# A change to a kernel

A Trainium2 kernel in Tile for eight cores. Each change is traced through the code before it is run; then its result is given, and at the end why.

## The inputs

From the reference program:

~~~python
D_MODEL = 2048
BATCH = 1
SEQ = 256
DEPTH = 1
MIX_WIDTH = D_MODEL
DN_WIDTH = MIX_WIDTH // 2
DN_HEAD_DIM = 128
DN_HEADS = DN_WIDTH // DN_HEAD_DIM
POOL_WIDTH = MIX_WIDTH - DN_WIDTH
POOL_WINDOWS = (2, 4, 8, 16)
POOL_GROUPS = len(POOL_WINDOWS)
POOL_GROUP_DIM = POOL_WIDTH // POOL_GROUPS
SHORT_CONV = 4
CHUNK = 64
D_FF = 5632
FFN_CONV = 3
EPS = 1e-6
IN_WIDTH = 4 * DN_WIDTH + 2 * DN_HEADS + POOL_WIDTH
kernel_name = "hybrid_gdn_pool_convffn"
_drawn_inputs = setup_float32
def setup_float32(seed: int = 0) -> dict:
    key = jax.random.key(0)
    ks = jax.random.split(key, 17)
    nrm = lambda k, shape, s: jax.random.normal(k, shape, dtype=jnp.float32) * s
    L = DEPTH
    dt = jnp.exp(jax.random.uniform(ks[5], (L, DN_HEADS), minval=math.log(1e-3), maxval=math.log(0.1)))
    return {
        "x": nrm(ks[0], (BATCH, SEQ, D_MODEL), 1.0),
        "norm1_w": 1.0 + nrm(ks[1], (L, D_MODEL), 0.02),
        "w_in": nrm(ks[2], (L, D_MODEL, IN_WIDTH), D_MODEL ** -0.5),
        "conv_qkv_w": nrm(ks[3], (L, SHORT_CONV, 3 * DN_WIDTH), SHORT_CONV ** -0.5),
        "a_log": jnp.log(jax.random.uniform(ks[4], (L, DN_HEADS), minval=1.0, maxval=16.0)),
        "dt_bias": dt + jnp.log(-jnp.expm1(-dt)),
        "out_norm_w": 1.0 + nrm(ks[6], (L, DN_HEAD_DIM), 0.02),
        "pool_w": nrm(ks[7], (L, POOL_GROUPS, POOL_GROUP_DIM, POOL_GROUP_DIM), POOL_GROUP_DIM ** -0.5),
        "pool_scale": 1.0 + nrm(ks[8], (L, POOL_WIDTH), 0.02),
        "w_out": nrm(ks[9], (L, MIX_WIDTH, D_MODEL), MIX_WIDTH ** -0.5),
        "norm2_w": 1.0 + nrm(ks[10], (L, D_MODEL), 0.02),
        "w_up": nrm(ks[11], (L, D_MODEL, 2 * D_FF), D_MODEL ** -0.5),
        "conv_ffn_w": nrm(ks[12], (L, FFN_CONV, 2 * D_FF), FFN_CONV ** -0.5),
        "conv_ffn_b": nrm(ks[13], (L, 2 * D_FF), 0.01),
        "w_down": nrm(ks[14], (L, D_FF, D_MODEL), D_FF ** -0.5),
        "final_norm_w": 1.0 + nrm(ks[15], (D_MODEL,), 0.02),
    }
def setup_float32(seed=0):
    import zlib
    import numpy as np
    out = dict(_drawn_inputs(seed))
    spreads = {}
    factors = {'norm1_w': 3.317,
     'out_norm_w': 24.589,
     'pool_scale': 20.493,
     'norm2_w': 13.902,
     'conv_ffn_b': 27.463,
     'final_norm_w': 7.525}
    for name, (base, spread) in spreads.items():
        noise = np.random.default_rng([zlib.crc32(name.encode()), seed]).standard_normal(out[name].shape)
        drawn = base * np.exp(spread * noise) if base else spread * noise
        out[name] = __import__('jax').numpy.asarray(drawn.astype(out[name].dtype))
    for name, factor in factors.items():
        out[name] = (out[name] * factor).astype(out[name].dtype)
    return out
def setup_inputs():
    return {k: jnp.asarray(v).astype(jnp.bfloat16) for k, v in setup_float32(0).items()}
~~~

## The kernel

This version passes the check below. Parts that the changes do not touch are left out, as marked.

~~~python
from contextlib import ExitStack
import ml_dtypes
import numpy as np
import concourse.bass as bass
from concourse import mybir
BF = mybir.dt.bfloat16
F32 = mybir.dt.float32
I32 = mybir.dt.int32
AF = mybir.ActivationFunctionType
OP = mybir.AluOpType
MUL, ADD, SUB = OP.mult, OP.add, OP.subtract
GRP = [list(range(8))]
EPS = 1e-6
# ... lines 14 to 30 left out
def kernel(tc, ins, outs):
# ... lines 32 to 36 left out
    ds = bass.ds
# ... lines 38 to 40 left out
    wk = es.enter_context(tc.sbuf_pool(name="wk", bufs=2))
# ... lines 42 to 47 left out
    def acc(shape, dt=F32):
        return pa.tile(shape, dt, name="acc", tag="acc")
    def gps(shape, dt=F32):
        return pg.tile(shape, dt, name="gps", tag="gps")
    def hold(dma, after):
        tc.add_manual_dep(dma.ins, after.ins.name,
                          mybir.DependencyInfo(mybir.DependencyClass.Sync, mybir.DependencyReason.DATA), reason="DMA turn")
    HS = [slice(0, 128), slice(128, 256)]
    R2 = range(2)
    mm, dve, act, pool = nc.tensor.matmul, nc.vector, nc.scalar, nc.gpsimd
    x, w_in = ins["x"], ins["w_in"]
    wr = w_in[0].rearrange("(k p) c -> p k c", p=128)
    idb = sb.tile([128, 128], BF, name="idb")
# ... lines 61 to 66 left out
    neg_t, neg_s = negs[:, 0, :], negs[:, 1, :]
# ... lines 68 to 90 left out
    for i in R2:
        pool.affine_select(out=upf[:, i, :], in_=upf[:, i, :], compare_op=OP.is_ge, fill=0.0, base=0, pattern=[[1, 128]], channel_multiplier=-1)
    fcw, fcb = ins["conv_ffn_w"][0], ins["conv_ffn_b"]
    tiny = [(prmB[0:2, :], ins["norm2_w"][0, ds(pid * 256, 256)].rearrange("(k p) -> k p", p=128)),
            (prmB[2:4, :], ins["pool_scale"][0, ds(grp * 256, 256)].rearrange("(k p) -> k p", p=128))]
    for gi in R2:
        tiny += [(prmB[4 + 15 * gi:19 + 15 * gi, :], fcw[:, ds(pid * 704 + 5632 * gi, 640)].rearrange("j (r c) -> j r c", c=128)),
                 (prmB[34:37, 64 * gi:64 * gi + 64], fcw[:, ds(pid * 704 + 5632 * gi + 640, 64)]),
                 (prmB[37 + 5 * gi:42 + 5 * gi, :], fcb[0, ds(pid * 704 + 5632 * gi, 640)].rearrange("(r c) -> r c", c=128)),
                 (prmB[47:48, 64 * gi:64 * gi + 64], fcb[0:1, ds(pid * 704 + 5632 * gi + 640, 64)])]
    def load_tiny():
        if tiny:
            o_, i_ = tiny.pop(0)
# ... lines 104 to 106 left out
    w_all = fr.tile([128, 4, 16, 128], BF, name="w_all")
    for kk in range(4):
        nc.sync.dma_start(out=w_all[:, 1, 4 * kk:4 * kk + 4, :], in_=wr[:, 4 * kk:4 * kk + 4, ds(1024 + pid * 128, 128)])
    cb = fr.tile([128, 3 * 128], BF, name="cb")
    nc.sync.dma_start(out=cb[:], in_=cb_d[:, :])
    def load_w(t):
        for kk in range(2):
            nc.sync.dma_start(out=w_all[:, t, 8 * kk:8 * kk + 8, :], in_=wr[:, 8 * kk:8 * kk + 8, ds(1024 * t + pid * 128, 128)])
# ... lines 115 to 117 left out
    w_u = fr.tile([128, 16, 256], BF, name="w_u")
    for kk in range(2):
        nc.sync.dma_start(out=w_u[:, 8 * kk:8 * kk + 8, :], in_=wr[:, 8 * kk:8 * kk + 8, ds(4112 + grp * 256, 256)])
        load_tiny()
    pmat = fr.tile([128, 2, 128], BF, name="pmat")
    nc.sync.dma_start(out=pmat[:], in_=pw_d[ds(pid, 1)].rearrange("g p a t -> (g p) a t"))
    w_p = fr.tile([128, 2, 256], BF, name="w_p")
    nc.sync.dma_start(out=w_p[:], in_=ins["pool_w"][0, ds(grp, 1)].rearrange("g (a p) d -> p (g a) d", p=128))
    load_w(3)
    while tiny:
        load_tiny()
    onw = fr.tile([128, 128], BF, name="onw")
    nc.sync.dma_start(out=onw[:], in_=ins["out_norm_w"][0:1, :].to_broadcast([128, 128]))
    xs = fr.tile([128, 2, 256], BF, name="xs")
    nc.sync.dma_start(out=xs[:], in_=x[0, :, ds(pid * 256, 256)].rearrange("(h p) c -> p h c", p=128))
    w_o = fr.tile([128, 16, 256], BF, name="w_o")
    for kk in (1, 0):
        nc.sync.dma_start(out=w_o[:, 8 * kk:8 * kk + 8, :],
                          in_=ins["w_out"][0, 1024 * kk:1024 * kk + 1024, ds(pid * 256, 256)].rearrange("(k p) c -> p k c", p=128))
    wu = sb.tile([128, 16, 1408], BF, name="wu")
    wur = ins["w_up"][0].rearrange("(k p) c -> p k c", p=128)
    wu_dma = []
    for lo, n in ((0, 256), (256, 256), (512, 192)):
        for gi in R2:
            for kk in range(4):
                wu_dma.append(nc.sync.dma_start(out=wu[:, 4 * kk:4 * kk + 4, 704 * gi + lo:704 * gi + lo + n],
                                                in_=wur[:, 4 * kk:4 * kk + 4, ds(5632 * gi + pid * 704 + lo, n)]))
    wd = sb.tile([128, 8, 5, 256], BF, name="wd")
    wdr = ins["w_down"][0]
    wd_dma = []
    for s in range(5):
        for a in R2:
            wd_dma.append(nc.sync.dma_start(
                out=wd[:, 4 * a:4 * a + 4, s, :],
                in_=wdr.rearrange("(r f) c -> f r c", r=8)[128 * s:128 * s + 128, 4 * a:4 * a + 4, ds(pid * 256, 256)]))
    wd5 = sb.tile([128, 4, 256], BF, name="wd5")
    for r in range(8):
        nc.sync.dma_start(out=wd5[16 * r:16 * r + 16, :, :],
                          in_=wdr[704 * r + 640:704 * r + 704, ds(pid * 256, 256)].rearrange("(j p) c -> p j c", p=16))
    fnw = sb.tile([128, 256], BF, name="fnw")
    nc.sync.dma_start(out=fnw[:], in_=ins["final_norm_w"][ds(pid * 256, 256)].unsqueeze(0).to_broadcast([128, 256]))
# ... lines 159 to 163 left out
    onesb = sb.tile([128, 128], BF, name="onesb")
    onesf = sb.tile([128, 128], F32, name="onesf")
    dummy = sb.tile([128, 1], F32, name="dummy")
    idf = sb.tile([128, 128], F32, name="idf")
    lvl = [cb[:, 128 * i:128 * i + 128] for i in range(3)]
    pc = fr.tile([128, 28], F32, name="pc")
    n1c = pc[:, 0:16]
    diag = fr.tile([128, 8, 128], BF, name="diag")
    eh2 = [sb.tile([128, 16, 128], BF, name=f"eh2{h}") for h in R2]
    ess = [sb.tile([8, 128], F32, name=f"ess{h}") for h in R2]
    ead = [fr.tile([128, 8, 128], BF, name=f"ead{h}") for h in R2]
    eap = fr.tile([128, 8, 256], BF, name="eap")
    ss1 = fr.tile([128, 2], F32, name="ss1")
    rstd1 = fr.tile([128, 2], F32, name="rstd1")
    xT = fr.tile([128, 16, 256], BF, name="xT")
    r1bc = fr.tile([128, 256], F32, name="r1bc")
    cols = sb.tile([128, 12, 2], F32, name="cols")
    _b, g, t0, _t, gc, ngc, ktl, egc, t1, rb, bl, e0 = (cols[:, i, :] for i in range(12))
    adf = fr.tile([128, 2], F32, name="adf")
    raw = fr.tile([128, 3, 260], BF, name="raw")
    s2 = fr.tile([128, 3, 256], BF, name="s2")
    sq_, sk_, sv_ = (s2[:, t, :] for t in range(3))
    ssq = fr.tile([128, 2, 2], F32, name="ssq")
    D = [fr.tile([128, 128], F32, name=f"D{h}") for h in R2]
    DT = [fr.tile([128, 128], F32, name=f"DT{h}") for h in R2]
    cvq = fr.tile([128, 256], F32, name="cvq")
    egrow = fr.tile([128, 128], F32, name="egrow")
    gb = [fr.tile([128, 128], F32, name=f"gb{h}") for h in R2]
    pcb = sb.tile([128, 48], F32, name="pcb")
# ... lines 193 to 197 left out
    dve.memset(epsc, EPS)
    dve.memset(phalf2[:], 0.5)
    dve.memset(epsrow[:], 4 * EPS)
    dve.memset(onesb[:], 1.0)
# ... lines 202 to 204 left out
    pp = gps([128, 16], BF)
    nc.tensor.transpose(pp[:], nrm1[:], idb[0:16, 0:16])
    dve.tensor_copy(n1c, pp[:])
    dve.tensor_copy(idf[:], idb[:])
    def transpose_x(h, kk):
        pt = (gps if kk % 2 else acc)([128, 4, 128], BF)
        for k in range(4):
            nc.tensor.transpose(pt[:, k, :], x_sb[:, h, (kk * 4 + k) * 128:(kk * 4 + k + 1) * 128], idb[:])
        dve.tensor_tensor(out=xT[:, kk * 4:kk * 4 + 4, HS[h]], in0=pt[:],
                          in1=n1c[:, kk * 4:kk * 4 + 4].unsqueeze(2).to_broadcast([128, 4, 128]), op=MUL)
    def square_x(h):
        act.activation(eh2[h][:].rearrange("p k t -> p (k t)"), x_sb[:, h, :], AF.Square, accum_out=ss1[:, h:h + 1])
    def warm(n):
        p = gps([128, 128])
        for i in range(n):
            mm(p[:], idb[:], idb[:], start=(i == 0), stop=(i == n - 1))
# ... lines 221 to 227 stand in the diff
        for k in range(16):
            mm(pb[:].rearrange("p t h -> p (t h)"), xT[:, k, HS[h]], w_ba[:, k, :], start=(k == 0), stop=(k == 15))
        pbs.append(pb)
    square_x(0)
    square_x(1)
    for h in R2:
        for kk in range(4):
            transpose_x(h, kk)
            if (h, kk) == (1, 2):
                dve.tensor_scalar(ss1[:], ss1[:], 1.0 / 2048, EPS, op0=MUL, op1=ADD)
        if h == 0:
            warm(2)
    pool.tensor_tensor(out=rstd1[:], in0=ss1[:], in1=mhalf2, op=OP.pow)
    pt_ = gps([128, 12], BF)
    nc.tensor.transpose(pt_[:], taps[:], idb[0:12, 0:12])
    logits(0)
    logits(1)
    pk = [acc([128, 128]) for _ in R2]
    def proj_k(h, lo, hi):
# ... lines 247 to 259 stand in the diff
        dg = wk.tile([128, 128], F32, name="dg")
        dve.tensor_scalar(dg[:], idf[:], rstd1[:, h:h + 1], None, op0=MUL)
        dgs.append(dg)
    for h in R2:
        dve.tensor_scalar(bl[:, h:h + 1], pbs[h][:, 0, ds(vpid, 1)], rstd1[:, h:h + 1], None, op0=MUL)
    nbeta = cols[:, 3, :]
    proj_k(0, 0, 8)
    rps = gps([128, 256])
    for h in R2:
        mm(rps[:, HS[h]], onesf[:], dgs[h][:], start=True, stop=True)
    act.activation(g, e0, AF.Ln, bias=onec)
    dve.tensor_copy(r1bc[:], rps[:])
    proj_k(0, 8, 16)
    proj_k(1, 0, 6)
    act.activation(t0, bl, AF.Tanh, scale=0.5)
    dve.scalar_tensor_tensor(g, t1, 0.0, g, op0=OP.max, op1=ADD)
    dve.tensor_scalar(g, g, adf[:, 0:1], -1.0, op0=MUL, op1=MUL)
    dve.tensor_tensor(out=raw[:, 1, 3:131], in0=pk[0][:], in1=r1bc[:, HS[0]], op=MUL)
    dve.tensor_scalar(gb[0][:], onesf[:], g[:, 0:1], None, op0=MUL)
    dve.tensor_scalar(nbeta, t0, 1.0, -0.5, op0=ADD, op1=MUL)
    pgc_ = []
    def cumsum():
# ... lines 282 to 292 stand in the diff
        mm(p[:], upf[:, 0, :], gb[h][:], start=False, stop=False)
        mm(p[:], idb[:], neg_s, start=False, stop=True)
        act.activation(D[h][:], p[:], AF.Exp)
# ... lines 296 to 305 stand in the diff
    def conv_q():
        c = cvq
        pool.tensor_scalar(c[:], raw[:, 0, 0:256], pc[:, 16:17], 0.0, op0=MUL, op1=ADD)
        for j in range(1, 4):
            tp = wk.tile([128, 256], F32, name="tapq")
            pool.tensor_scalar(tp[:], raw[:, 0, j:j + 256], pc[:, 16 + j:17 + j], 0.0, op0=MUL, op1=ADD)
            pool.tensor_tensor(out=c[:], in0=c[:], in1=tp[:], op=ADD)
    def conv_v():
        cur["cv"] = acc([128, 256])
        for j in range(4):
            mm(cur["cv"][:], diag[:, 4 + j, :], raw[:, 2, j:j + 256], start=(j == 0), stop=(j == 3))
    def silu2(t, sl, p):
        n = sl.stop - sl.start
# ... lines 319 to 332 stand in the diff
    rk = fr.tile([128, 2], F32, name="rk")
    def inverse(h):
        pq = gps([128, 128])
        conv_k(h, pq[:])
# ... lines 337 to 343 stand in the diff
        dve.tensor_tensor(out=sq[:], in0=sk_[:, HS[h]], in1=sk_[:, HS[h]], op=MUL)
        pss = gps([128, 1])
        mm(pss[:], epsrow[:], onesf[0:1, 0:1], start=True, stop=False)
        mm(pss[:], sq[:], onesb[:, 0:1], start=False, stop=True)
        dve.tensor_scalar(D[h][:], D[h][:], nbeta[:, h:h + 1], None, op0=MUL)
# ... lines 349 to 355 stand in the diff
        dve.tensor_tensor(out=P[:], in0=M[:], in1=lvl[0], op=MUL)
        dve.tensor_tensor(out=PT[:], in0=p[:], in1=lvl[0], op=MUL)
        dve.tensor_tensor(out=T[:], in0=P[:], in1=idb[:], op=ADD)
        Mo = [None] * 3
# ... lines 360 to 366 stand in the diff
        P2, P2T, Q2T = w_("P2", h), w_("P2T", h), w_("Q2T", h)
# ... lines 368 to 388 stand in the diff
            mm(pA[:], Tt[:], Mo[i][:], start=True, stop=True)
            N, NT, NI = w_("N", h), w_("NT", h), w_("NI", h)
# ... lines 391 to 404 stand in the diff
            if i < 2:
                pA = gps([128, 128])
                mm(pA[:], N2[:], Y[:], start=True, stop=True)
                T = w_("T", h)
# ... lines 409 to 415 stand in the diff
    QT = [fr.tile([128, 128], BF, name=f"QT{h}") for h in R2]
    ktm = fr.tile([128, 128], BF, name="ktm")
    qg = fr.tile([128, 128], BF, name="qg")
    gate = fr.tile([128, 2, 128], BF, name="gate")
    uT = fr.tile([128, 2, 144], BF, name="uT")
    yA = fr.tile([128, 256], BF, name="yA")
    yB = fr.tile([16, 256], BF, name="yB")
    opT = fr.tile([128, 2, 128], BF, name="opT")
    woff, vwoff = (tpid % 2) * 112, (vpid % 2) * 112
    cur = {}
    def pj(t, lo, hi):
        if lo == 0:
            cur[t] = acc([128, 256])
        for k in range(lo, hi):
            mm(cur[t][:], w_all[:, t, k, :], xT[:, k, :], start=(k == 0), stop=(k == 15))
# ... lines 431 to 483 stand in the diff
        pool.tensor_tensor(out=rb, in0=rk[:], in1=phalf2[:], op=OP.pow)
    def mk_rb2():
# ... lines 486 to 500 stand in the diff
    po, osc = [None, None], [None, None]
    odT = [fr.tile([128, 128], BF, name=f"odT{h}") for h in R2]
    def mk_wv(h):
        p = gps([128, 128])
        mm(p[:], TT[h][:], (rhsB if h else vb[0])[:], start=True, stop=True)
        dve.tensor_copy(wv[h][:], p[:])
    def mk_po(h):
        po[h] = gps([128, 128])
        if h == 1:
            mm(po[h][:], qg[:], S1[:], start=True, stop=False)
        mm(po[h][:], QT[h][:], wv[h][:], start=(h == 0), stop=True)
        oj = wk.tile([128, 128], BF, name="oj")
        osc[h] = wk.tile([128, 4], F32, name="osc")
        act.activation(oj[:], po[h][:], AF.Square, accum_out=osc[h][:, 0:1])
    def mk_s1():
        p = gps([128, 128])
        mm(p[:], ktm[:], wv[0][:], start=True, stop=True)
        dve.tensor_copy(S1[:], p[:])
    def mk_rhs():
        p = gps([128, 128])
        mm(p[:], sk_[:, HS[1]], S1[:], start=True, stop=True)
        dve.scalar_tensor_tensor(rhsB[:], p[:], nege[:, 1:2], vb[1][:], op0=MUL, op1=ADD)
    def nrm_o(h):
        dve.tensor_scalar(osc[h][:, 1:2], osc[h][:, 0:1], 1.0 / 128, epsq[:, h:h + 1], op0=MUL, op1=ADD)
        pool.tensor_tensor(out=osc[h][:, 2:3], in0=osc[h][:, 1:2], in1=mhalf, op=OP.pow)
    def mk_od(h):
        od = wk.tile([128, 128], BF, name="od")
        dve.scalar_tensor_tensor(od[:], po[h][:], osc[h][:, 2:3], gate[:, h, :], op0=MUL, op1=MUL)
        p = gps([128, 128], BF)
        nc.tensor.transpose(p[:], od[:], idb[:])
        return act.copy(odT[h][:], p[:])
    pend = []
    def send(cc, i, every, mine, pat):
        pend.append((i, every, cc.remote_dma_broadcast_einops(every, mine, remote_sem=cc.sems[i], repeat=pat)))
    def recv(cc, i):
        es_ = [e for e in pend if e[0] == i]
        if es_:
# ... lines 538 to 543 stand in the diff
    e2 = [eh2[h][:].rearrange("p (r m) t -> p r m t", m=2) for h in R2]
    with tc.collective(replica_groups=GRP, shared_outs=[eap[:], ead[0][:], ead[1][:], ess[0][:], e2[0], ess[1][:], e2[1]], sems=7) as cc:
        iA, iB = inverse(0), inverse(1)
        next(iA)
# ... lines 548 to 593 stand in the diff
        nrm_o(1)
        wps = {}
        def w_out_pre(h):
            wps[h] = [acc([128, 128]) for _ in R2]
            for m in R2:
                mm(wps[h][m][:], xs[:, h, HS[m]], idb[:], start=True, stop=False)
            if h == 0:
                recv(cc, 0)
            for m in R2:
                for r in range(8):
                    mm(wps[h][m][:], w_o[:, 8 + r, HS[m]], eap[:, 2 * (r // 2) + h, HS[r % 2]], start=False, stop=False)
        def w_out_half(h):
            h2s = wk.tile([128, 2, 128], BF, name="h2s")
            x2q = wk.tile([128, 2, 128], BF, name="x2q")
            ps_ = wps[h]
            recv(cc, 1 + h)
            for m in R2:
                for r in range(8):
                    mm(ps_[m][:], w_o[:, r, HS[m]], ead[h][:, r, :], start=False, stop=(r == 7))
                act.activation(x2q[:, m, :], ps_[m][:], AF.Square)
                last = dve.tensor_scalar(h2s[:, m, :], ps_[m][:], pcb[:, m:m + 1], None, op0=MUL)
            ps = gps([1, 128])
            for m in R2:
                mm(ps[:], onesb[:, 0:1], x2q[:, m, :], start=(m == 0), stop=(m == 1))
            ssr = wk.tile([1, 128], F32, name="ssr")
            dve.tensor_copy(ssr[:], ps[:])
# ... lines 620 to 627 stand in the diff
            mm(pb[:], ess[h][:], onesf[0:8, 0:1], start=True, stop=True)
            sc = nsc[h] = wk.tile([128, 2], F32, name="sc")
            dve.tensor_scalar(sc[:, 0:1], pb[:], 1.0 / 2048, EPS, op0=MUL, op1=ADD)
            pool.tensor_tensor(out=sc[:, 1:2], in0=sc[:, 0:1], in1=mhalf, op=OP.pow)
            nsc[h] = wk.tile([128, 128], F32, name="dg")
            dve.tensor_scalar(nsc[h][:], idf[:], sc[:, 1:2], None, op0=MUL)
        def norm2_b(h):
            pr = gps([128, 128])
            mm(pr[:], onesf[:], nsc[h][:], start=True, stop=True)
            act.copy(rbc[h][:], pr[:])
# ... lines 638 to 677 stand in the diff
        if i < 10:
            g_, r_ = divmod(i, 5)
            tap = [4 + 15 * g_ + 5 * j + r_ for j in range(3)]
            b_ = 37 + 5 * g_ + r_
        else:
            tap, b_ = [34, 35, 36], 47
        c0 = fw.tile([128, 128], F32, name="c0")
        c1 = fw.tile([128, 128], F32, name="c1")
        c2 = fw.tile([128, 128], BF, name="c2", tag=f"c2_{i}", bufs=1)
        act.activation(c0[:], ub[:, i, o:o + 128], AF.Identity, scale=pcb[:, tap[2]:tap[2] + 1], bias=pcb[:, b_:b_ + 1])
        dve.scalar_tensor_tensor(c1[:], ub[:, i, o - 1:o + 127], pcb[:, tap[1]:tap[1] + 1], c0[:], op0=MUL, op1=ADD)
        dve.scalar_tensor_tensor(c2[:], ub[:, i, o - 2:o + 126], pcb[:, tap[0]:tap[0] + 1], c1[:], op0=MUL, op1=ADD)
        return c2
    def up_tile(h, i):
        return up_ev(h, i, up_mm(h, i))
    glus = {}
    def glu(s, h, cg, cv):
        sg = fw.tile([128, 128], BF, name="sg")
        if s < 5:
            act.activation(sg[:], cg[:], AF.Silu)
            glus[s, h] = dve.tensor_tensor(out=actp[s][:, HS[h]], in0=sg[:], in1=cv[:], op=MUL)
        else:
            act.activation(sg[64:128, :], cg[0:64, :], AF.Silu)
            dve.tensor_tensor(out=actp[s][64:128, HS[h]], in0=sg[64:128, :], in1=cg[64:128, :], op=MUL)
    order = tc.manual_schedule(engines={ET.PE, ET.Pool})
    order.__enter__()
    outs_act = [e[:] for e in eact] + [eact5[:]]
    with tc.collective(replica_groups=GRP, shared_outs=outs_act, sems=6) as cc:
# ... lines 706 to 719 stand in the diff
                    norm2_b(1)
                    cg = [up_ev(1, 0, p0), up_tile(1, 1)]
                else:
                    cg = [up_tile(h, s) for s in ss if s < 5]
                for j, s in enumerate(ss):
                    if s == 5:
                        cg.append(up_tile(h, 10))
                        sqrt_in = cg[1]
                    cv = up_tile(h, 5 + s) if s < 5 else None
                    glu(s, h, cg[j], cv)
                    if s == 1 and h == 0:
                        norm2_a(1)
                        residual()
                    if h == 1:
                        if s < 5:
                            send(cc, s, eact[s][:], actp[s][:], FW)
                        else:
                            for jj in range(4):
                                send(cc, s, eact5[:, jj, :], actp[s][64 + 16 * jj:80 + 16 * jj, :], "R p f -> S (R p) f")
            if ss[0] == 2:
                recv(cc, 0)
                recv(cc, 1)
        for s in range(2, 6):
            recv(cc, s)
    act.activation(dummy[:], sqrt_in[:, 0:1], AF.Sqrt, scale=0.0, bias=onec)
    CP = [[(0, 256)], [(0, 128), (128, 256)]]
    osb = [bk.tile([128, 8, 256], BF, name=f"osb{h}") for h in R2]
    ssf = [wk.tile([128, 2], F32, name=f"ssf{h}") for h in R2]
    sst = [wk.tile([128, 3], F32, name=f"sst{h}") for h in R2]
    def down(h, ci, lo_s, hi_s):
# ... lines 750 to 766 stand in the diff
            dve.tensor_copy(fin[:, n:n + 1].bitcast(F32), ssf[h][:, 0:1])
        send(cc, slot, efin[h][:, :, lo // 2:hi // 2 + last], fin[:], FW)
    def store(h):
        st = sst[h]
        dve.reduce_sum(st[:, 0:1], efin[h][:, :, 128:129].bitcast(F32).rearrange("p r o -> p (r o)"), axis=mybir.AxisListType.X)
        act.activation(st[:, 1:2], st[:, 0:1], AF.Sqrt, scale=1.0 / 2048, bias=epsc)
# ... lines 773 to 780 stand in the diff
        down(1, 0, 0, 4)
        down(0, 0, 4, 6)
        finish(0, 0, cc, 0)
        down(1, 0, 4, 6)
        finish(1, 0, cc, 1)
        down(1, 1, 0, 6)
        recv(cc, 0)
        store(0)
        finish(1, 1, cc, 2)
        recv(cc, 1)
        recv(cc, 2)
# ... lines 792 to 794 left out
~~~

## The check

Each version is built for the chip and then run in the instruction-level simulator with its race detector on. The run must end, and the outputs must be finite and agree with the reference within bounds. A version can fail by a data race, a semaphore race, a deadlock, NaN or inf, wrong values, a read of memory that it has not written, or a refusal by the build. The simulator fills memory that was never written with NaN and refuses most reads of bytes that still belong to an earlier tile. Tile gives a tile its slot at its first write; tiles of one tag take their slots in the order in which the code first writes them, while other ready work may be reordered; a deadlock over slots is found when the kernel is built.

## Change 1, to the kernel above

~~~diff
--- before.py
+++ after.py
@@ -221,7 +221,10 @@
     def mk_diag(i, t):
         for j in range(4):
             c = 16 + 4 * t + j
-            pool.tensor_scalar(diag[:, i + j, :], idb[:], pc[:, c:c + 1], 0.0, op0=MUL, op1=ADD)
+            if t == 1:
+                act.activation(diag[:, i + j, :], idb[:], AF.Copy, scale=pc[:, c:c + 1])
+            else:
+                pool.tensor_scalar(diag[:, i + j, :], idb[:], pc[:, c:c + 1], 0.0, op0=MUL, op1=ADD)
     pbs = []
     def logits(h):
         pb = gps([128, 2, 8])
@@ -247,13 +250,13 @@
         for k in range(lo, hi):
             mm(pk[h][:], w_all[:, 1, k, :], xT[:, k, HS[h]], start=(k == 0), stop=(k == 15))
     dve.tensor_copy(pc[:, 16:28], pt_[:])
+    mk_diag(0, 1)
     dve.tensor_copy(adf[:], adt[:])
     for h in R2:
         dve.tensor_scalar(t1[:, h:h + 1], pbs[h][:, 1, ds(vpid, 1)], rstd1[:, h:h + 1], adf[:, 1:2], op0=MUL, op1=ADD)
     dve.scalar_tensor_tensor(t0, t1, -1.0, t1, op0=MUL, op1=OP.min)
     pool.tensor_tensor(out=e0, in0=ebase2, in1=t0, op=OP.pow)
     pool.tensor_tensor(out=adf[:, 0:1], in0=cst[:, 3:4], in1=adf[:, 0:1], op=OP.pow)
-    mk_diag(0, 1)
     mk_diag(4, 2)
     dgs = []
     for h in R2:
@@ -282,11 +285,13 @@
         pgc = gps([128, 2, 2])
         mm(pgc[:, 0, :], upf[:, 0, :], g, start=True, stop=True)
         mm(pgc[:, 1, :], onesf[:], g, start=True, stop=True)
-        dve.tensor_copy(gc, pgc[:, 0, :])
-        dve.tensor_scalar(ngc, pgc[:, 0, :], -1.0, None, op0=MUL)
-        dve.tensor_tensor(out=ktl, in0=pgc[:, 1, :], in1=gc, op=SUB)
-        act.activation(ktl, ktl, AF.Exp)
-        act.activation(egc, gc, AF.Exp)
+        def post():
+            dve.tensor_copy(gc, pgc[:, 0, :])
+            dve.tensor_scalar(ngc, pgc[:, 0, :], -1.0, None, op0=MUL)
+            dve.tensor_tensor(out=ktl, in0=pgc[:, 1, :], in1=gc, op=SUB)
+            act.activation(egc, gc, AF.Exp)
+            act.activation(ktl, ktl, AF.Exp)
+        return post
     def decay(h):
         p = gps([128, 128])
         mm(p[:], gb[h][:], upf[:, 1, :], start=True, stop=False)
@@ -296,10 +301,12 @@
     def decay_t(h):
         p = gps([128, 128])
         mm(p[:], gb[h][:], upf[:, 0, :], start=True, stop=True)
-        if h == 1:
-            act.activation(egrow[:], p[:], AF.Exp)
-        dve.tensor_tensor(out=DT[h][:], in0=p[:], in1=neg_t, op=ADD)
-        act.activation(DT[h][:], DT[h][:], AF.Exp, bias=ngc[:, h:h + 1])
+        def post():
+            if h == 1:
+                act.activation(egrow[:], p[:], AF.Exp)
+            dve.tensor_tensor(out=DT[h][:], in0=p[:], in1=neg_t, op=ADD)
+            return lambda: act.activation(DT[h][:], DT[h][:], AF.Exp, bias=ngc[:, h:h + 1])
+        return post
     def conv_k(h, p):
         for j in range(4):
             mm(p, diag[:, j, :], raw[:, 1, 128 * h + j:128 * h + j + 128], start=(j == 0), stop=(j == 3))
@@ -319,14 +326,15 @@
         th = wk.tile([128, 256], F32, name="th")
         act.activation(th[:, 0:n], p, AF.Tanh, scale=0.5)
         dve.scalar_tensor_tensor(s2[:, t, sl], th[:, 0:n], 1.0, p, op0=ADD, op1=MUL)
-    def sumsq(t, hs):
+    def sumsq_q():
         sq = wk.tile([128, 256], BF, name="sq")
-        lo, hi = 128 * hs[0], 128 * hs[-1] + 128
-        dve.tensor_tensor(out=sq[:, lo:hi], in0=s2[:, t, lo:hi], in1=s2[:, t, lo:hi], op=MUL)
-        pss = gps([128, 2])
-        for h in hs:
-            mm(pss[:, h:h + 1], sq[:, HS[h]], onesb[:, 0:1], start=True, stop=True)
-        dve.tensor_scalar(ssq[:, t, hs[0]:hs[-1] + 1], pss[:, hs[0]:hs[-1] + 1], 4 * EPS, None, op0=ADD)
+        dve.tensor_tensor(out=sq[:], in0=s2[:, 0, :], in1=s2[:, 0, :], op=MUL)
+        def post():
+            pss = gps([128, 2])
+            for h in R2:
+                mm(pss[:, h:h + 1], sq[:, HS[h]], onesb[:, 0:1], start=True, stop=True)
+            return lambda: dve.tensor_scalar(epsq[:], pss[:], 4 * EPS, 128 * EPS, op0=ADD, op1=MUL)
+        return post
     def w_(nm, h, dt=BF):
         return wk.tile([128, 128], dt, name=nm, tag=f"{nm}{h}")
     TT = [None, None]
@@ -337,7 +345,7 @@
         silu2(1, HS[h], pq[:])
         if h == 0:
             decay(0)
-        yield
+        yield 1
         p = gps([128, 128])
         mm(p[:], sk_[:, HS[h]], sk_[:, HS[h]], start=True, stop=True)
         sq = wk.tile([128, 128], BF, name="sqk")
@@ -349,7 +357,7 @@
         dve.reciprocal(rk[:, h:h + 1], pss[:])
         M = w_("M", h)
         dve.scalar_tensor_tensor(M[:], p[:], rk[:, h:h + 1], D[h][:], op0=MUL, op1=MUL)
-        yield
+        yield 1
         p = gps([128, 128], BF)
         nc.tensor.transpose(p[:], M[:], idb[:])
         P, PT, T = w_("P", h), w_("PT", h), w_("T", h)
@@ -360,7 +368,7 @@
         for i in (1, 2):
             Mo[i] = fr.tile([128, 128], BF, name=f"Mo{h}{i}")
             pool.tensor_tensor(out=Mo[i][:], in0=M[:], in1=lvl[i], op=MUL)
-        yield
+        yield 1
         pA, pB = gps([128, 128]), gps([128, 128])
         mm(pB[:], P[:], PT[:], start=True, stop=True)
         mm(pA[:], PT[:], P[:], start=True, stop=True)
@@ -368,21 +376,21 @@
         act.copy(P2T[:], pB[:])
         dve.tensor_tensor(out=Q2T[:], in0=pB[:], in1=idb[:], op=ADD)
         act.copy(P2[:], pA[:])
-        yield
+        yield 1
         pA, pB = gps([128, 128]), gps([128, 128])
         mm(pA[:], Q2T[:], T[:], start=True, stop=True)
         mm(pB[:], P2[:], P2T[:], start=True, stop=True)
         T2, Q4T = w_("T2", h), w_("Q4T", h)
         act.copy(T2[:], pA[:])
         dve.tensor_tensor(out=Q4T[:], in0=pB[:], in1=idb[:], op=ADD)
-        yield
+        yield 1
         pA, pB = gps([128, 128]), gps([128, 128])
         mm(pA[:], Q4T[:], T2[:], start=True, stop=True)
         mm(pB[:], T2[:], Q4T[:], start=True, stop=True)
         T, Tt = w_("T", h), w_("Tt", h)
         act.copy(T[:], pA[:])
         dve.tensor_copy(Tt[:], pB[:])
-        yield
+        yield 1
         for i in (1, 2):
             pA, pB = gps([128, 128]), gps([128, 128])
             mm(pB[:], Mo[i][:], Tt[:], start=True, stop=True)
@@ -391,14 +399,14 @@
             dve.tensor_tensor(out=NI[:], in0=pB[:], in1=idb[:], op=ADD)
             act.copy(NT[:], pB[:])
             act.copy(N[:], pA[:])
-            yield
+            yield 1
             pA, pB = gps([128, 128]), gps([128, 128])
             mm(pA[:], NI[:], T[:], start=True, stop=True)
             mm(pB[:], N[:], NT[:], start=True, stop=True)
             Y, N2 = w_("Y", h), w_("N2", h)
             act.copy(Y[:], pA[:])
             dve.tensor_tensor(out=N2[:], in0=pB[:], in1=idb[:], op=ADD)
-            yield
+            yield 1
             pB = gps([128, 128])
             mm(pB[:], Y[:], N2[:], start=True, stop=True)
             Tt = w_("Tt", h)
@@ -409,7 +417,7 @@
                 act.copy(T[:], pA[:])
             dve.tensor_copy(Tt[:], pB[:])
             TT[h] = Tt
-            yield
+            yield 1
     epsq = fr.tile([128, 2], F32, name="epsq")
     nege = fr.tile([128, 2], F32, name="nege")
     vb = [fr.tile([128, 128], BF, name=f"vb{h}") for h in R2]
@@ -431,53 +439,63 @@
     def pj_raw(t):
         dve.tensor_tensor(out=raw[:, t, 3:259], in0=cur[t][:], in1=r1bc[:], op=MUL)
     def pj_silu(t):
-        silu2(t, slice(0, 256), (cur["cv"] if t else cvq)[:])
+        src = (cur["cv"] if t else cvq)[:]
+        th = wk.tile([128, 256], F32, name="th")
+        act.activation(th[:], src, AF.Tanh, scale=0.5)
+        return lambda: dve.scalar_tensor_tensor(s2[:, t, :], th[:], 1.0, src, op0=ADD, op1=MUL)
     def pj_u(c, lo, hi):
         if lo == 0:
-            cur["u"] = acc([128, 144])
+            cur["u", c] = acc([128, 144])
         for k in range(lo, hi):
-            mm(cur["u"][:], w_u[:, k, 128 * c:128 * c + 128], xT[:, k, ds(woff, 144)], start=(k == 0), stop=(k == 15))
+            mm(cur["u", c][:], w_u[:, k, 128 * c:128 * c + 128], xT[:, k, ds(woff, 144)], start=(k == 0), stop=(k == 15))
     def ev_u(c):
-        dve.tensor_tensor(out=uT[:, c, :], in0=cur["u"][:], in1=r1bc[:, ds(vwoff, 144)], op=MUL)
+        dve.tensor_tensor(out=uT[:, c, :], in0=cur["u", c][:], in1=r1bc[:, ds(vwoff, 144)], op=MUL)
     def pool_mix():
         pA, pB = acc([128, 256]), gps([16, 256])
         for c in R2:
             mm(pA[:], uT[:, c, 0:128], w_p[:, c, :], start=(c == 0), stop=(c == 1))
         for c in R2:
             mm(pB[:], uT[:, c, 128:144], w_p[:, c, :], start=(c == 0), stop=(c == 1))
-        dve.tensor_copy(yA[:], pA[:])
-        act.copy(yB[:], pB[:])
+        def post():
+            dve.tensor_copy(yA[:], pA[:])
+            act.copy(yB[:], pB[:])
+        return post
     def pool_out():
         p = acc([128, 2, 128])
         for c in R2:
             mm(p[:, c, :], yA[:, 128 * c:128 * c + 128], pmat[:, 0, :], start=True, stop=False)
             mm(p[:, c, :], yB[:, 128 * c:128 * c + 128], pmat[0:16, 1, :], start=False, stop=True)
-        for c in R2:
-            dve.tensor_scalar(opT[:, c, :], p[:, c, :], pcb[:, 2 + c:3 + c], None, op0=MUL)
+        def post():
+            for c in R2:
+                dve.tensor_scalar(opT[:, c, :], p[:, c, :], pcb[:, 2 + c:3 + c], None, op0=MUL)
+            send(cc, 0, eap[:], opT[:].rearrange("p c t -> p (c t)"), FW)
+        return post
     def pj_z(h, lo, hi):
         if lo == 0:
-            cur["z"] = acc([128, 128])
+            cur["z", h] = acc([128, 128])
         for k in range(lo, hi):
-            mm(cur["z"][:], xT[:, k, HS[h]], w_all[:, 3, k, :], start=(k == 0), stop=(k == 15))
+            mm(cur["z", h][:], xT[:, k, HS[h]], w_all[:, 3, k, :], start=(k == 0), stop=(k == 15))
     def ev_z(h):
         zt = wk.tile([128, 128], F32, name="zt")
         th = wk.tile([128, 128], F32, name="thz")
-        dve.tensor_scalar(zt[:], cur["z"][:], rstd1[:, h:h + 1], 0.5, op0=MUL, op1=MUL)
+        dve.tensor_scalar(zt[:], cur["z", h][:], rstd1[:, h:h + 1], 0.5, op0=MUL, op1=MUL)
         act.activation(th[:], zt[:], AF.Tanh)
-        dve.scalar_tensor_tensor(zt[:], th[:], 1.0, zt[:], op0=ADD, op1=MUL)
-        dve.tensor_tensor(out=gate[:, h, :], in0=zt[:], in1=onw[:], op=MUL)
+        def post():
+            dve.scalar_tensor_tensor(zt[:], th[:], 1.0, zt[:], op0=ADD, op1=MUL)
+            dve.tensor_tensor(out=gate[:, h, :], in0=zt[:], in1=onw[:], op=MUL)
+        return post
     def mk_vb(h):
         p = gps([128, 128], BF)
         nc.tensor.transpose(p[:], sv_[:, HS[h]], idb[:])
-        dve.tensor_scalar(vb[h][:], p[:], rb[:, h:h + 1], None, op0=MUL)
+        return lambda: dve.tensor_scalar(vb[h][:], p[:], rb[:, h:h + 1], None, op0=MUL)
     def mk_qt(h):
         p = gps([128, 128])
         mm(p[:], sk_[:, HS[h]], sq_[:, HS[h]], start=True, stop=True)
-        dve.tensor_tensor(out=QT[h][:], in0=p[:], in1=DT[h][:], op=MUL)
+        return lambda: dve.tensor_tensor(out=QT[h][:], in0=p[:], in1=DT[h][:], op=MUL)
     def mk_ktm():
         p = gps([128, 128], BF)
         nc.tensor.transpose(p[:], sk_[:, HS[0]], idb[:])
-        dve.tensor_scalar(ktm[:], p[:], ktl[:, 0:1], None, op0=MUL)
+        return lambda: dve.tensor_scalar(ktm[:], p[:], ktl[:, 0:1], None, op0=MUL)
     def mk_qg():
         dve.tensor_tensor(out=qg[:], in0=sq_[:, HS[1]], in1=egrow[:], op=MUL)
     def mk_rb():
@@ -486,15 +504,13 @@
         dve.scalar_tensor_tensor(rb, rb, -0.5, nbeta, op0=MUL, op1=MUL)
         dve.tensor_tensor(out=nege[:], in0=rk[:], in1=nbeta, op=MUL)
         dve.tensor_tensor(out=nege[:], in0=nege[:], in1=egc, op=MUL)
-    def mk_epsq():
-        dve.tensor_scalar(epsq[:], ssq[:, 0, :], 128 * EPS, None, op0=MUL)
     def raw_k1():
         dve.tensor_tensor(out=raw[:, 1, 131:259], in0=pk[1][:], in1=r1bc[:, HS[1]], op=MUL)
         dve.tensor_scalar(gb[1][:], onesf[:], g[:, 1:2], None, op0=MUL)
     def mk_pcb():
         p = gps([128, 128], BF)
         nc.tensor.transpose(p[:], prmB[:], idb[:])
-        act.copy(pcb[:], p[:, 0:48])
+        return lambda: act.copy(pcb[:], p[:, 0:48])
     S1 = fr.tile([128, 128], BF, name="S1")
     rhsB = fr.tile([128, 128], BF, name="rhsB")
     wv = [fr.tile([128, 128], BF, name=f"wv{h}") for h in R2]
@@ -538,6 +554,17 @@
             cc.wait_inc(cc.sems[i], sum(e[2] for e in es_), acquire=[e[1] for e in es_])
         for e in es_:
             pend.remove(e)
+    def up_mm(h, i):
+        p = gps([128, 128])
+        for k in range(16):
+            if i < 10:
+                base = i * 128 if i < 5 else 704 + (i - 5) * 128
+                w = wu[:, k, base:base + 128]
+            else:
+                w = wmix[0][:, k, :]
+            mm(p[:], w, eh2[h][:, k, :], start=(k == 0), stop=(k == 15))
+        return p
+    wmix = []
     x2f = sb.tile([128, 2, 256], F32, name="x2f")
     rbc = [sb.tile([128, 128], F32, name=f"rbc{h}") for h in R2]
     FW = "R p f -> S p R f"
@@ -548,46 +575,56 @@
         proj_k(1, 6, 14)
         next(iA)
         proj_k(1, 14, 16)
+        pj(0, 0, 3)
+        next(iA)
         raw_k1()
-        pj(0, 0, 5)
-        next(iB)
-        decay(1)
-        pj(0, 5, 8)
+        pj(0, 3, 6)
         units = lambda f, t, lo, hi, c=1, w=1: [(c, (lambda k=k: f(t, k, k + w))) for k in range(lo, hi, w)]
-        fill = units(pj, 0, 8, 16) + [(1, cumsum), (0, lambda: pj_raw(0)), (0, mk_rb), (2, lambda: decay_t(0))]
-        fill += units(pj, 2, 0, 4) + [(0, conv_q), (2, lambda: decay_t(1))] + units(pj, 2, 4, 16)
-        fill += [(0, lambda: pj_raw(2))] + units(pj_u, 0, 0, 6, 1.13, 2) + [(4, conv_v)] + units(pj_u, 0, 6, 12, 1.13, 2)
-        fill += [(0, lambda: pj_silu(0)), (0, lambda: pj_silu(2))] + units(pj_u, 0, 12, 16, 1.13, 2)
-        fill += [(0, lambda: ev_u(0)), (1, lambda: sumsq(0, [0, 1])), (0, mk_rb2)] + units(pj_u, 1, 0, 8, 1.13, 2)
-        fill += [(1, lambda: mk_vb(0)), (1, lambda: mk_qt(0)), (0, mk_epsq)] + units(pj_u, 1, 8, 16, 1.13, 2)
-        fill += [(0, lambda: ev_u(1)), (1, mk_pcb), (1, mk_ktm)] + units(pj_z, 0, 0, 4, 1, 2)
-        fill += [(4, pool_mix), (1, lambda: mk_vb(1)), (0, mk_qg)] + units(pj_z, 0, 4, 12, 1, 2)
-        fill += [(2, pool_out), (0, lambda: send(cc, 0, eap[:], opT[:].rearrange("p c t -> p (c t)"), FW))] + units(pj_z, 0, 12, 16, 1, 2)
-        fill += [(0, lambda: ev_z(0)), (1, lambda: mk_qt(1))] + units(pj_z, 1, 0, 16, 1, 2) + [(0, lambda: ev_z(1))]
+        fill = units(pj, 0, 6, 8) + [(3, lambda: decay(1))] + units(pj, 0, 8, 16) + [(1, cumsum), (0, lambda: pj_raw(0)), (0, mk_rb)]
+        fill += units(pj, 2, 0, 4) + [(0, conv_q), (2, lambda: decay_t(0))] + units(pj, 2, 4, 10) + [(2, lambda: decay_t(1))] + units(pj, 2, 10, 16)
+        fill += units(pj_u, 0, 0, 2, 1.13, 2) + [(0, lambda: pj_raw(2))] + units(pj_u, 0, 2, 8, 1.13, 2) + [(4, conv_v)] + units(pj_u, 0, 8, 12, 1.13, 2)
+        fill += [(0, lambda: pj_silu(0)), (0, lambda: pj_silu(2))] + units(pj_u, 0, 12, 16, 1.13, 2) + units(pj_u, 1, 0, 2, 1.13, 2)
+        fill += [(0, lambda: ev_u(0)), (1, sumsq_q), (0, mk_rb2)] + units(pj_u, 1, 2, 8, 1.13, 2)
+        fill += [(1, lambda: mk_vb(0)), (1, lambda: mk_qt(0))] + units(pj_u, 1, 8, 16, 1.13, 2)
+        fill += units(pj_z, 0, 0, 4, 1, 2) + [(0, lambda: ev_u(1)), (1, mk_pcb), (1, mk_ktm)] + units(pj_z, 0, 4, 8, 1, 2)
+        fill += [(4, pool_mix), (1, lambda: mk_vb(1)), (0, mk_qg)] + units(pj_z, 0, 8, 16, 1, 2)
+        fill += [(2, pool_out), (0, lambda: ev_z(0)), (1, lambda: mk_qt(1))]
+        fill += units(pj_z, 1, 0, 16, 1, 2) + [(0, lambda: ev_z(1))]
+        posts = []
         def spend(n):
-            while fill and n > 0:
+            now = posts[:]
+            posts.clear()
+            for f in now:
+                r = f()
+                if callable(r):
+                    posts.append(r)
+            while fill and (n > 0 or fill[0][0] == 0):
                 c, f = fill.pop(0)
-                f()
+                r = f()
+                if callable(r):
+                    posts.append(r)
                 n -= c
-            while fill and fill[0][0] == 0:
-                fill.pop(0)[1]()
-        while True:
-            a = next(iA, 0)
+        def scan_a():
+            mk_wv(0)
+            yield 1
+            mk_po(0)
+            mk_s1()
+            nrm_o(0)
+            yield 1
+        b, rest = 1, scan_a()
+        while b != 0:
+            if next(iA, 0) == 0:
+                next(rest, 0)
             spend(2.5)
             b = next(iB, 0)
             spend(2.5)
-            if a == 0 and b == 0:
-                break
-        mk_wv(0)
-        spend(2)
-        mk_po(0)
-        mk_s1()
-        nrm_o(0)
-        spend(3)
+        for _ in rest:
+            spend(2)
         mk_rhs()
         spend(2)
         mk_wv(1)
-        spend(99)
+        while fill or posts:
+            spend(99)
         tA = mk_od(0)
         send(cc, 1, ead[0][:], odT[0][:], FW)
         mk_po(1)
@@ -620,8 +657,9 @@
             for m in R2:
                 dve.tensor_copy(x2f[:, m, HS[h]], ps_[m][:])
             send(cc, 4 + 2 * h, e2[h], h2s[:], "R p m t -> S p R m t")
-            send(cc, 3 + 2 * h, ess[h][:], ssr[:], "R p f -> S (R p) f")
-            return last
+            if h == 0:
+                send(cc, 3, ess[0][:], ssr[:], "R p f -> S (R p) f")
+            return last, ssr
         nsc = {}
         def norm2_a(h):
             pb = gps([128, 1])
@@ -638,40 +676,39 @@
         w_out_pre(0)
         tB = mk_od(1)
         send(cc, 2, ead[1][:], odT[1][:], FW)
-        oA = w_out_half(0)
+        oA, _ = w_out_half(0)
         act.activation(dummy[:], onec, AF.Silu)
         w_out_pre(1)
-        oB = w_out_half(1)
-        for lo, hi, after in ((6, 8, tA), (8, 10, tB), (10, 14, oA), (14, 99, oB)):
+        oB, ssrB = w_out_half(1)
+        for lo, hi, after in ((6, 8, tA), (8, 10, oA), (10, 99, oB)):
             for d in wu_dma[lo:hi]:
                 hold(d, after)
-        for i in (3, 4, 5, 6):
-            recv(cc, i)
+        recv(cc, 3)
+        recv(cc, 4)
+        p0 = up_mm(0, 0)
+        norm2_a(0)
+        send(cc, 5, ess[1][:], ssrB[:], "R p f -> S (R p) f")
+        p1 = up_mm(0, 1)
+        norm2_b(0)
+        recv(cc, 5)
+        recv(cc, 6)
     order.__exit__(None, None, None)
     front.__exit__(None, None, None)
     bk = es.enter_context(tc.sbuf_pool(name="back", bufs=1, reuse_waits="tile"))
     ub = bk.tile([128, 11, 258], BF, name="ub")
     dve.memset(ub[:, :, 0:2], 0.0)
-    wmix = bk.tile([128, 16, 128], BF, name="wmix")
+    wmix.append(bk.tile([128, 16, 128], BF, name="wmix"))
     eact = [bk.tile([128, 8, 256], BF, name=f"eact{s}") for s in range(5)]
     eact5 = bk.tile([128, 4, 256], BF, name="eact5")
     actp = [bk.tile([128, 256], BF, name=f"actp{s}") for s in range(6)]
     efin = [bk.tile([128, 8, 129], I32, name=f"efin{h}") for h in R2]
-    yacc = [acc([128, 256]) for _ in R2]
+    yacc = [[acc([128, 256])], [acc([128, 128]), gps([128, 128])]]
     def residual():
         for h in R2:
-            for m in range(2):
-                mm(yacc[h][:, HS[m]], x2f[:, m, HS[h]], idf[:], start=(m == 0), stop=False, skip_group_check=True)
-    def up_mm(h, i):
-        p = gps([128, 128])
-        for k in range(16):
-            if i < 10:
-                base = i * 128 if i < 5 else 704 + (i - 5) * 128
-                w = wu[:, k, base:base + 128]
-            else:
-                w = wmix[:, k, :]
-            mm(p[:], w, eh2[h][:, k, :], start=(k == 0), stop=(k == 15))
-        return p
+            for m in R2:
+                y = yacc[h][m * h]
+                o = 0 if h else 128 * m
+                mm(y[:, o:o + 128], x2f[:, m, HS[h]], idf[:], start=(m == 0 or h == 1), stop=False, skip_group_check=True)
     def up_ev(h, i, p):
         o = 2 + h * 128
         dve.tensor_tensor(out=ub[:, i, o:o + 128], in0=p[:], in1=rbc[h][:], op=MUL)
@@ -706,14 +743,10 @@
         for ss in ((0, 1), (2, 3), (4, 5)):
             if ss[0] == 4:
                 for g_ in R2:
-                    w_c = dve.tensor_copy(wmix[:, :, 64 * g_:64 * g_ + 64], wu[:, :, 704 * g_ + 640:704 * g_ + 704])
+                    w_c = dve.tensor_copy(wmix[0][:, :, 64 * g_:64 * g_ + 64], wu[:, :, 704 * g_ + 640:704 * g_ + 704])
                     hold(w_c, glus[2, 1])
             for h in R2:
                 if ss[0] == 0 and h == 0:
-                    p0 = up_mm(0, 0)
-                    norm2_a(0)
-                    p1 = up_mm(0, 1)
-                    norm2_b(0)
                     cg = [up_ev(0, 0, p0), up_ev(0, 1, p1)]
                 elif ss[0] == 0:
                     p0 = up_mm(1, 0)
@@ -750,17 +783,17 @@
         lo, hi = CP[h][ci]
         for s in range(lo_s, min(hi_s, 5)):
             for r in range(8):
-                mm(yacc[h][:, lo:hi], eact[s][:, r, HS[h]], wd[:, r, s, lo:hi], start=False, stop=False, skip_group_check=True)
+                mm(yacc[h][ci][:], eact[s][:, r, HS[h]], wd[:, r, s, lo:hi], start=False, stop=False, skip_group_check=True)
         if hi_s == 6:
             for a in range(4):
-                mm(yacc[h][:, lo:hi], eact5[:, a, HS[h]], wd5[:, a, lo:hi], start=False, stop=(a == 3), skip_group_check=True)
+                mm(yacc[h][ci][:], eact5[:, a, HS[h]], wd5[:, a, lo:hi], start=False, stop=(a == 3), skip_group_check=True)
     def finish(h, ci, cc, slot):
         lo, hi = CP[h][ci]
-        n, last, p = (hi - lo) // 2, ci == len(CP[h]) - 1, yacc[h]
+        n, last, p = (hi - lo) // 2, ci == len(CP[h]) - 1, yacc[h][ci]
         fin = wk.tile([128, n + last], I32, name="fin", tag=f"fin{h}{ci}", bufs=1)
         fj = wk.tile([128, 256], BF, name="fj")
-        act.activation(fj[:, lo:hi], p[:, lo:hi], AF.Square, accum_out=ssf[h][:, ci:ci + 1])
-        dve.tensor_tensor(out=fin[:, 0:n].bitcast(BF), in0=p[:, lo:hi], in1=fnw[:, lo:hi], op=MUL)
+        act.activation(fj[:, lo:hi], p[:], AF.Square, accum_out=ssf[h][:, ci:ci + 1])
+        dve.tensor_tensor(out=fin[:, 0:n].bitcast(BF), in0=p[:], in1=fnw[:, lo:hi], op=MUL)
         if last and ci:
             dve.tensor_tensor(out=fin[:, n:n + 1].bitcast(F32), in0=ssf[h][:, 0:1], in1=ssf[h][:, 1:2], op=ADD)
         elif last:
@@ -773,8 +806,11 @@
         dve.reciprocal(st[:, 2:3], st[:, 1:2])
         for c in range(4):
             rs = slice(2 * c, 2 * c + 2)
-            dve.tensor_scalar(osb[h][:, rs, :], efin[h][:, rs, 0:128].bitcast(BF), st[:, 2:3], None, op0=MUL)
-            (nc.sync if c % 2 == 0 else nc.scalar).dma_start(out=out[0, HS[h], 512 * c:512 * c + 512],
+            if h == 1 and c == 1:
+                act.activation(osb[h][:, rs, :], efin[h][:, rs, 0:128].bitcast(BF), AF.Copy, scale=st[:, 2:3])
+            else:
+                dve.tensor_scalar(osb[h][:, rs, :], efin[h][:, rs, 0:128].bitcast(BF), st[:, 2:3], None, op0=MUL)
+            (nc.scalar if h == 1 and c % 2 else nc.sync).dma_start(out=out[0, HS[h], 512 * c:512 * c + 512],
                                                              in_=osb[h][:, rs, :].rearrange("p r c -> p (r c)"))
     with tc.collective(replica_groups=GRP, shared_outs=[efin[0][:], efin[1][:]], sems=3) as cc:
         down(0, 0, 0, 4)
~~~

### Trace

1. Hunks in order.
- `mk_diag`: the t==1 products move from Pool to ScalarE (`AF.Copy`, scale `pc[:, c:c+1]`). The call moves to just after `pc[:, 16:28]` is filled.
- `cumsum`, `decay_t`, `sumsq_q`, `pj_silu`, `pool_mix`, `pool_out`, `ev_z`, `mk_vb`, `mk_qt`, `mk_ktm`, `mk_pcb`: the PE part stays, and the readers move into a returned closure.
- `inverse`: each `yield` becomes `yield 1`.
- `cur["u", c]` and `cur["z", h]` become separate keys per index.
- `up_mm` moves earlier, and `wmix` becomes a list.
- The fill list is reordered. `spend` runs queued closures first, and `scan_a` runs inside the loop.
- `send(cc, 5, ...)` moves after `norm2_a(0)`. `p0` and `p1` are computed before `order.__exit__`.
- `yacc` becomes three tiles, one of them gps. `residual`, `down` and `finish` index them. `store` puts one scaling on ScalarE and changes the DMA queues.

2. `mk_diag(0, 1)`. Operands are `idb` (SBUF bf16), a [128,1] fp32 scale and bf16 output in SBUF. The Trainium skill's ScalarE page allows a per-partition pointer scale. `pc[:, 16:20]` is written by `dve.tensor_copy(pc[:, 16:28], pt_[:])` on the line just above the call. This is closed by that line.

3. How many steps does `inverse` have? The yields come after conv/silu (1), M (2), Mo (3), P2 (4), T2 (5) and T/Tt (6), then three for each of i=1 and i=2, so 12 in all. Before the loop `next(iA)` runs three times: the kept one after `iA, iB = ...`, the one after `proj_k(1, 6, 14)` and the new one after `pj(0, 0, 3)`. Iteration n therefore makes call 3+n. Iteration 9 reaches yield 12, and in iteration 10 `next(iA, 0)` gives 0. `iB` starts in iteration 1 and gives 0 in iteration 13.

4. `spend(2.5)`, two per iteration, is S1, S2 and so on. It first runs the closures queued before it, then takes fill while n > 0 or the head costs 0.
- S1: pj0 6, 7, decay(1), n = -2.5. S2: pj0 8-10. S3: 11-13. S4: 14, 15, cumsum, then the zero-cost pj_raw(0) and mk_rb.
- S5: cumsum's closure, pj2 0-2. S6: pj2 3, conv_q, decay_t(0). S7: pj2 4-6. S8: 7-9. S9: decay_t(1) (n = 0.5), pj2 10. S10: 11-13.
- S11: pj2 14, 15, pj_u0 0, pj_raw(2). S12: pj_u0 2, 4, 6. S13: conv_v. S14: pj_u0 8, 10 (n = 0.24), both pj_silu, pj_u0 12.

5. Does `mk_rb` read `rk[:]` before `rk[:, 1]` exists? `dve.reciprocal(rk[:, h:h + 1], pss[:])` is in stage 2. iB reaches stage 2 in iteration 2, before S4, and iA did so before the loop. Both columns are written, so this closes.

6. Does the Exp of `DT[0]` read `ngc` before its write? cumsum's closure runs in S5. decay_t(0) is taken in S6, its add runs in S7 and its Exp in S8. The order holds. For h=1 the same chain is S9, S10, S11.

7. Continue.
- S15: silu closures write s2[0] and s2[2]; then pj_u0 14, pj_u1 0 (n = 0.24), ev_u(0), sumsq_q, mk_rb2.
- S16: the pss matmuls, pj_u1 2, 4, 6.
- S17 (iteration 9): epsq closure; mk_vb(0), mk_qt(0), pj_u1 8.
- S18: vb[0] and QT[0] closures; pj_u1 10, 12, 14.
- S19 (iteration 10): pj_z0 0 (1.5), 2 (0.5), ev_u(1), mk_pcb (-0.5). The head is now mk_ktm at cost 1, so the loop stops.
- S20: pcb closure; mk_ktm (1.5), pj_z0 4 (0.5), 6 (-0.5). Stop, with mk_ktm's closure queued.

`sumsq_q` reads s2[0] after the closures of the same S15, so that read is ordered.

8. `scan_a` against these. In iteration 10, before S19, the first `next(rest, 0)` runs `mk_wv(0)`. It needs TT[0] (iteration 9, yield 12) and vb[0] (S18), and both are written. In iteration 11, before S21, the second `next(rest, 0)` runs `mk_po(0)`, `mk_s1()` and `nrm_o(0)`. QT[0] is from S18 and epsq from S17, so `mk_po` and `nrm_o` have their inputs.

9. Does `mk_s1` have its input? It issues `mm(p[:], ktm[:], wv[0][:], start=True, stop=True)`. The only printed writer is the closure `lambda: dve.tensor_scalar(ktm[:], p[:], ktl[:, 0:1], None, op0=MUL)`. It was queued in S20 and runs at the head of S21. S21 comes after `next(rest, 0)` in iteration 11. The transpose that `mk_ktm` issues in S20 fills only the gps tile, not `ktm`. `ktm` is `fr.tile([128, 128], BF, name="ktm")`, with no memset in the printed code.

10. Could the costs shift this? All costs from S17 on restart from 2.5 in each call, and the decisive ones are 2.5 - 1 - 1 = 0.5 exactly, so rounding plays no part. For the closure to precede iteration 11, mk_ktm would have to be taken by S19, where n is -0.5 after mk_pcb. It is not taken. In the old code `mk_s1` came after the loop, and `mk_ktm` wrote `ktm` at once.

11. Tile derives read-after-write from the traced order. The matmul is traced before the write, so it gets no edge from that write; the later write is at most ordered after the matmul. The stationary operand is thus never-written SBUF, NaN in the simulator, and S1 then feeds `mk_rhs` and `mk_po(1)`. A tile also gets its slot at its first write, so this read precedes even the slot.

12. Remaining places.
- `up_mm` touches `wmix[0]` only for i = 10, after the append.
- `p0` needs `eh2[0]`, which `recv(cc, 4)` orders. `norm2_a(0)` follows `recv(cc, 3)`. Slots 5 and 6 are received before the exit.
- `yacc[1][1]` occupies a gps slot until `finish(1, 1)`. The pool's depth is in left-out lines, so nothing is concluded.
- In `residual`, h=1 uses `yacc[1][m]` with start=True on each own tile. h=0 keeps start only for m=0, with m=1 overwriting cleared bits, as the Trainium skill's PSUM page describes.

13. Weighing: the `ktm` read in step 9 follows from fixed Python arithmetic and holds on every schedule. The forecast is a read of unwritten memory at `mk_s1`. NaN from it, or a stop by the builder because the tile has no slot, are the lesser possibilities for how it shows.

Verdict before the run: it reads memory that it has not written, or goes out of bounds (chance of passing: 4 in 100).

### Result

The version read memory that it had not written, or went out of bounds.

~~~text
concourse.bass_interp.WorkerFailure: Worker process crashed during simulation: 1 (exit code 1), 2 (exit code 1), 3 (exit code 1), 4 (exit code 1), 5 (exit code 1), 6 (exit code 1), 7 (exit code 1), 8 (exit code 1)
Worker 1 raised RuntimeError: Attempt to read data for sbuf tensor ktm_447 (id: 69) accessed memory that's uninitialized
(The other workers' errors are in this exception's `raised`, and on stderr.)
~~~

## Trying a fix

Steps 9 and 10 found it: the uninitialized `ktm_447` is `ktm`, read by `mk_s1` in iteration 11 before S21 runs its closure. The write must fall by S20. Swapping `mk_ktm` with `mk_pcb`, whose reader `pool_out` comes later, supplies that and keeps deferral.

~~~diff
--- before.py
+++ after.py
@@ -587,5 +587,5 @@
         fill += [(0, lambda: ev_u(0)), (1, sumsq_q), (0, mk_rb2)] + units(pj_u, 1, 2, 8, 1.13, 2)
         fill += [(1, lambda: mk_vb(0)), (1, lambda: mk_qt(0))] + units(pj_u, 1, 8, 16, 1.13, 2)
-        fill += units(pj_z, 0, 0, 4, 1, 2) + [(0, lambda: ev_u(1)), (1, mk_pcb), (1, mk_ktm)] + units(pj_z, 0, 4, 8, 1, 2)
+        fill += units(pj_z, 0, 0, 4, 1, 2) + [(0, lambda: ev_u(1)), (1, mk_ktm), (1, mk_pcb)] + units(pj_z, 0, 4, 8, 1, 2)
         fill += [(4, pool_mix), (1, lambda: mk_vb(1)), (0, mk_qg)] + units(pj_z, 0, 8, 16, 1, 2)
         fill += [(2, pool_out), (0, lambda: ev_z(0)), (1, lambda: mk_qt(1))]
~~~

`mk_ktm` now runs in S19 and its closure heads S20, before `mk_s1`. `sk_` and `ktl` are ready long before. `mk_pcb` moves to S20 and writes `pcb` in S21; the `pool_out` closure reads it in S24. Both helpers take one equal gps tile and cost 1, so the slot sequence and later `spend` calls keep their shape. The remaining risk is a second fault behind the first, in the moved sends or the three `yacc` tiles. Chance of passing: 80 in 100.

The patched version passed the check.

The pass confirms the cause and the forecast. The swap cures the fault: `ktm` is written at the head of S20, before iteration 11, and no order is added beyond it. The deferral and the loop stay; only the `mk_pcb` transpose gives way by one call. The order still rests on counted costs, so a changed cost or yield could bring the fault back. The patched version was not run on a chip.

## Why change 1 failed

The deciding rule is Tile's: dependencies follow traced order, so a read traced before its first write has no writer to wait for, and Tile places no wait on that write.

Before the change, 24 calls of `spend` covered at least 60 of cost, and `mk_ktm` ended at 56.08.

A chip would be harmed: by this code the matmul takes whatever bytes lie there, and `S1` and the outputs go wrong (not run).

The trace in hindsight. The forecast was right, and for the real cause. Step 9 decided it, resting on the counts of steps 3, 7 and 8, which recount exactly. Two earlier lines are inexact, and nothing turned on them. Step 1 says that in every function it lists the PE part stays and the readers move, but in `sumsq_q` the `pss` matmuls themselves move into the closure, as step 7 has it, and `pj_silu` and `ev_z` have no PE part. Step 2 names the wrong columns: with t == 1, `c = 16 + 4 * t + j` makes the scales `pc[:, 20:24]`, which the same copy writes.

Step 13 left open NaN or a build stop; the result settles that the simulator refuses the read itself. Step 12 left the gps depth to left-out lines; the patched version keeps those tiles and passes.

To carry over. When a producer's write is deferred into a returned closure and its consumer is moved into the loop that runs those closures, count for each tile the point at which the closure runs and the one at which the consumer is traced; the closure must come first.
